# A change to a kernel

A Trainium2 kernel in raw Bass. Each change is traced through the code before it is run; then its result is given, and at the end why.

## The inputs

From the reference program:

~~~python
D_MODEL = 1024
BATCH = 1
SEQ = 512
DEPTH = 2
CHUNK = 64
Q_BLOCK = 128
HEAD_DIM = 64
A_HEADS = D_MODEL // HEAD_DIM
A_KV_HEADS = 4
IDX_HEADS = 8
IDX_DIM = 64
TOPK_MAX = 256
B_HEADS = D_MODEL // HEAD_DIM
D_FF = 4 * D_MODEL
ROPE_THETA = 10000.0
EPS = 1e-6
N_A = DEPTH // 2
N_B = DEPTH - N_A
A_Q = A_HEADS * HEAD_DIM
A_KV = A_KV_HEADS * HEAD_DIM
A_QI = IDX_HEADS * IDX_DIM
A_IN = A_Q + 2 * A_KV + A_QI + IDX_DIM + IDX_HEADS
A_SPLITS = [A_Q, A_Q + A_KV, A_Q + 2 * A_KV, A_Q + 2 * A_KV + A_QI, A_Q + 2 * A_KV + A_QI + IDX_DIM]
B_QK = B_HEADS * HEAD_DIM
B_KV_IN = 2 * B_QK + B_HEADS
N_MIXERS = 2
N_ATTN_LAYERS = (DEPTH + N_MIXERS - 1) // N_MIXERS
N_GMLP_LAYERS = DEPTH // N_MIXERS
N_HEADS = D_MODEL // HEAD_DIM
N_KV_HEADS = N_HEADS // 4
KV_GROUP = N_HEADS // N_KV_HEADS
Q_WIDTH = N_HEADS * HEAD_DIM
KV_WIDTH = N_KV_HEADS * HEAD_DIM
QKV_WIDTH = Q_WIDTH + 2 * KV_WIDTH
ROPE_PAIRS_AXIS = HEAD_DIM // 4
GRID_W = 64
GMLP_FFN = 6 * D_MODEL
N_MOD = 6
def setup_inputs(seed=0):
    out = dict(first_inputs(seed))
    for name, value in second_inputs(seed + 1).items():
        if name != "x":
            out[name + "_2"] = value
    return out
def setup_inputs(seed=0):
    import zlib
    import numpy as np
    out = dict(_drawn_inputs(seed))
    spreads = {}
    factors = {'g_attn_a': 3.299,
     'g_kv': 8.0,
     'g_attn_b': 8.0,
     'g_mlp': 4.682,
     'g_final': 5.289,
     'norm1_g_2': 2.997,
     'attn_q_norm_g_2': 8.0,
     'attn_k_norm_g_2': 8.0,
     'gmlp_b_in_2': 63.414,
     'gmlp_ln_g_2': 40.637,
     'gmlp_ln_b_2': 200.0,
     'gmlp_b_s_2': 43.427,
     'norm2_g_2': 8.0}
    for name, (base, spread) in spreads.items():
        noise = np.random.default_rng([zlib.crc32(name.encode()), seed]).standard_normal(out[name].shape)
        drawn = base * np.exp(spread * noise) if base else spread * noise
        out[name] = __import__('jax').numpy.asarray(drawn.astype(out[name].dtype))
    for name, factor in factors.items():
        out[name] = (out[name] * factor).astype(out[name].dtype)
    return out
~~~

## The kernel

This version passes the check below. Parts that the changes do not touch are left out, as marked.

~~~python
from contextlib import ExitStack
import numpy as np
import concourse.bass as bass
from concourse import mybir
ALU = mybir.AluOpType
ACT_F = mybir.ActivationFunctionType
F32 = mybir.dt.float32
F32R = mybir.dt.float32r
P = 128
S = 512
D = 1024
NT = S // P
KC = D // P
UC = 256
EPS = 1e-6
BIG = 1e30
USED = -3e38
SHUT = -1e38
STAGE = 99
class Engine:
    def __init__(self, sem):
        self.sem, self.count, self.seen, self.eng = sem, 0, {}, None
    def wait(self, waits):
        for sem, value in flat(waits):
            if self.seen.get(sem.name, 0) < value:
                self.seen[sem.name] = value
                self.eng.wait_ge(sem, value)
    def __call__(self, issue, *waits, inc=True):
        self.wait(waits)
        done = issue(self.eng)
        if not inc:
            return None
        done.then_inc(self.sem, 1)
        self.count += 1
        return (self.sem, self.count)
    def last(self):
        return (self.sem, self.count)
class Loader(Engine):
    def __init__(self):
        self.at, self.seen, self.eng = {}, {}, None
    def load(self, sem, issue, *waits):
        self.wait(waits)
        issue(self.eng).then_inc(sem, 16)
        self.at[sem.name] = self.at.get(sem.name, 0) + 16
        return (sem, self.at[sem.name])
def flat(waits):
    for w in waits:
        if w is None:
            continue
        if isinstance(w, tuple) and len(w) == 2 and isinstance(w[1], int):
            yield w
        else:
            yield from flat(w)
class Buf:
    def __init__(self, ap, free=()):
        self.ap, self.ready, self.free = ap, [], list(free)
class Split:
    def __init__(self, hi, lo, free=()):
        self.hi, self.lo = hi, lo
        self.ready = [[] for _ in range(KC)]
        self.free = list(free)
def program(nc, t, consts, out):
    with ExitStack() as ctx:
        PE, ACT, DVE, POOL = (Engine(ctx.enter_context(nc.semaphore(n))) for n in ("pe", "act", "dve", "pool"))
        SP, ACTQ = Loader(), Loader()
        for engine, issuer in ((PE, nc.tensor), (ACT, nc.scalar), (DVE, nc.vector), (POOL, nc.gpsimd), (SP, nc.sync), (ACTQ, nc.scalar)):
            engine.eng = issuer
        body(nc, ctx, t, consts, out, PE, ACT, DVE, POOL, SP, ACTQ)
def body(nc, ctx, t, consts, out, PE, ACT, DVE, POOL, SP, ACTQ):
    def sem(name):
        return ctx.enter_context(nc.semaphore(name))
    def sb(name, shape, dt=F32, stack=ctx):
        return stack.enter_context(nc.sbuf_tensor(name, shape, dt))
    banks = [Buf(ctx.enter_context(nc.psum_tensor(f"bank{i}", [P, 512], F32))) for i in range(8)]
    HT = sb("HT", [P, KC, S])
    h_ready = [[] for _ in range(KC)]
    X = Split(sb("Xhi", [P, KC, S], F32R), sb("Xlo", [P, KC, S], F32R))
    NRAW, NSP = 2, 2
# ... lines 79 to 85 left out
    rstd = Buf(sb("rstd", [P, S]))
# ... lines 87 to 99 left out
    MOD = [sb(f"MOD{i}", [P, 48]) for i in range(2)]
    GM = sb("GM", [P, 4, KC])
# ... lines 102 to 109 left out
    def scratch():
        b = tmp[tmp_at[0] % len(tmp)]
        tmp_at[0] += 1
        return b
    held_at = [0]
    def hold():
        b = held[held_at[0] % len(held)]
        held_at[0] += 1
        return b
    later = []
    def defer(n, fn):
        later.append([n, fn])
    def tick(force=False):
        for item in later:
            item[0] -= 1
        while True:
            due = [item for item in later if force or item[0] <= 0]
            if not due:
                return
            later.remove(due[0])
            due[0][1]()
    s_const = sem("const_in")
    def const(dst, name):
        src = consts[name]
        return SP.load(s_const, lambda e, dst=dst, src=src: e.dma_start(dst, src))
# ... lines 135 to 140 left out
    def phase_end():
        return [PE.last(), ACT.last(), DVE.last(), POOL.last()]
    def block_of(w, r0, c0, n):
        return w[r0:r0 + D, c0:c0 + n].rearrange("(c p) n -> p c n", p=P)
    plan = []
    def plan_cols(name, w, c0, n, r0=0):
        for c in range(c0, c0 + n, UC):
            k = min(UC, c0 + n - c)
            plan.append((name, block_of(w, r0, c, k), k))
# ... lines 150 to 152 left out
        def up_g(g):
            plan_cols(name + "u", up, g * D, D)
        def down_g(g):
            plan_cols(name + "d", down, 0, D, r0=g * D)
# ... lines 157 to 197 left out
    def load_next():
        n = loaded[0]
        if n >= len(plan):
            return
        name, src, k = plan[n]
        k = UC if name == "ada" else k
        place = raw[n % NRAW]
        loads[n] = SP.load(raw_sem[n % NRAW], lambda e, place=place, src=src, k=k: e.dma_start(place.ap[:, :, 0:k], src), place.free)
        place.free = []
        loaded[0] += 1
# ... lines 208 to 239 left out
        place.free = [tok]
        a.ready = [tok]
        def sums():
            b = banks[7]
            for j in range(2):
                m = PE(lambda e, j=j: e.matmul(b.ap[:, j:j + 1], a.ap[:, j * P:(j + 1) * P], ones[:, 0:1], start=True, stop=True),
                       a.ready, b.free)
            a.free = [m]
            d = DVE(lambda e: e.tensor_tensor(MOD[layer][:, col:col + 2], b.ap[:, 0:2],
                                              V2[:, layer * 48 + col:layer * 48 + col + 2], ALU.add), m, v2_ready)
            b.free = [d]
            mod_ready[layer] = [d]
        defer(3, sums)
    current = []
    def unit(name):
        while used[0] not in splits:
            if plan[used[0]][0] == "ada" and used[0] < split_at[0]:
                used[0] += 1
                continue
            split_next()
        n = used[0]
        used[0] += 1
        got, slot, ready = splits.pop(n)
        assert got == name, (got, name)
        return slot, ready
    gb = [0]
    def gemm_bank():
        b = banks[gb[0] % 4]
        gb[0] += 1
        return b
    def gemm_fm(name, x, n_cols, evac, first=False):
        at = 0
        if first:
            gemm_fm_first(name, x, evac)
            at = UC
        while at < n_cols:
            slot, ready = unit(name)
            split_next()
            k = min(UC, n_cols - at)
            for j in range(0, k, P):
                m_cols = min(P, k - j)
                b = gemm_bank()
                n = 0
                for c in range(KC):
                    for w, v in ((whi, x.hi), (whi, x.lo), (wlo, x.hi)):
                        m = PE(lambda e, w=w, v=v, c=c, j=j, n=n, b=b, m_cols=m_cols: e.matmul(
                            b.ap[0:m_cols, :], w[slot][:, c, j:j + m_cols], v[:, c, :], start=(n == 0), stop=(n == 3 * KC - 1)),
                            ready[c], b.free, x.ready[c], inc=(n == 3 * KC - 1))
                        n += 1
                x.free = [m]
                wfree[slot] = [m]
                tick()
                evac((at + j) // P, b, m)
            at += k
    def gemm_fm_first(name, x, evac):
        slot, ready = unit(name)
        split_next()
        pair = [gemm_bank(), gemm_bank()]
        for c in range(KC):
            for j, b in enumerate(pair):
                for n, (w, v) in enumerate(((whi, x.hi), (whi, x.lo), (wlo, x.hi))):
                    m = PE(lambda e: e.matmul(b.ap[:], w[slot][:, c, j * P:(j + 1) * P], v[:, c, :],
                                              start=(c == 0 and n == 0), stop=(c == KC - 1 and n == 2)),
                           ready[c], b.free, x.ready[c], inc=(c == KC - 1 and n == 2))
                    if m:
                        b.ready = [m]
        x.free = [m]
        wfree[slot] = [m]
        for j, b in enumerate(pair):
            tick()
            evac(j, b, b.ready)
    def gemm_tm(name, x, n_cols, evac):
        at = 0
        while at < n_cols:
            slot, ready = unit(name)
            split_next()
            k = min(UC, n_cols - at)
            for i in range(NT):
                b = gemm_bank()
                n = 0
                for c in range(KC):
                    for v, w in ((x.hi, whi), (x.hi, wlo), (x.lo, whi)):
                        m = PE(lambda e, w=w, v=v, c=c, i=i, n=n, b=b, k=k: e.matmul(
                            b.ap[:, 0:k], v[:, c, i * P:(i + 1) * P], w[slot][:, c, 0:k], start=(n == 0), stop=(n == 3 * KC - 1)),
                            ready[c], b.free, x.ready[c], inc=(n == 3 * KC - 1))
                        n += 1
                x.free = [m]
                wfree[slot] = [m]
                tick()
                evac(i, at, k, b, m)
            at += k
    def square(c):
        b, q = banks[6], hold()
        a = ACT(lambda e: e.activation(q.ap[:], HT[:, c, :], ACT_F.Square), h_ready[c], q.free)
        def add():
            for i in range(NT):
                m = PE(lambda e: e.matmul(b.ap[:, i:i + 1], q.ap[:, i * P:(i + 1) * P], mean[:], start=(c == 0 and i == 0),
                                          stop=(c == KC - 1 and i == NT - 1), skip_group_check=True), a, b.free, d_const)
            q.free = [m]
        defer(1, add)
    def mean_square():
        tick(force=True)
        b, m = banks[6], PE.last()
        a = ACT(lambda e: e.activation(rcol[:, 0:NT], b.ap[:, 0:NT], ACT_F.Sqrt, bias=eps[:, 0:1]), m)
        d = DVE(lambda e: e.reciprocal(rcol[:, NT:2 * NT], rcol[:, 0:NT]), a)
        for i in range(NT):
            m = PE(lambda e: e.matmul(b.ap[:, i * P:(i + 1) * P], rcol[:, NT + i:NT + i + 1].to_broadcast([P, P]), ident[:],
                                      start=True, stop=True), a, d, i_in)
        a = ACT(lambda e: e.activation(rstd.ap[:], b.ap[:], ACT_F.Copy), m, rstd.free)
        b.free = [a]
        rstd.ready = [a]
    def normed(x, gain, shift, ready):
        def first(c):
            q = scratch()
            d = DVE(lambda e: e.scalar_tensor_tensor(q.ap[:], HT[:, c, :], gain[:, c:c + 1], rstd.ap[:], ALU.mult, ALU.mult),
                    rstd.ready, ready, q.free)
            rstd.free = [d]
            if shift is None:
                a = ACT(lambda e: e.activation(x.hi[:, c, :], q.ap[:], ACT_F.Copy), d, x.free)
            else:
                a = ACT(lambda e: e.activation(x.hi[:, c, :], q.ap[:], ACT_F.Identity, bias=shift[:, c:c + 1]), d, x.free)
            q.free = [a]
            return c, q, d, a
        def second(c, q, d, a):
            hi, lo = x.hi[:, c, :].bitcast(F32), x.lo[:, c, :]
            if shift is not None:
                p = DVE(lambda e: e.scalar_tensor_tensor(lo, q.ap[:], shift[:, c:c + 1], hi, ALU.add, ALU.subtract), a)
            elif c % 3 == 1:
                p = POOL(lambda e: e.tensor_tensor(lo, q.ap[:], hi, ALU.subtract), d, a)
            else:
                p = DVE(lambda e: e.tensor_tensor(lo, q.ap[:], hi, ALU.subtract), a)
            q.free = [p]
            x.ready[c] = [a, p]
        behind = None
        for c in range(KC):
            now = first(c)
            if behind:
                second(*behind)
            behind = now
        second(*behind)
    def add_to_h(o, b, m, gate=None, ready=(), last=True):
        if gate is None:
            d = DVE(lambda e: e.tensor_tensor(HT[:, o, :], b.ap[:], HT[:, o, :], ALU.add), m, h_ready[o])
        else:
            d = DVE(lambda e: e.scalar_tensor_tensor(HT[:, o, :], b.ap[:], gate[:, o:o + 1], HT[:, o, :], ALU.mult, ALU.add), m, h_ready[o], ready)
        b.free = [d]
        h_ready[o] = [d]
        if last:
            square(o)
    def mlp(name, gate=None, ready=()):
        with ExitStack() as region:
            free = phase_end()
            H = [Split(sb(f"{name}Hhi{i}", [P, KC, S], F32R, region), sb(f"{name}Hlo{i}", [P, KC, S], F32R, region), free) for i in range(2)]
            def up(g):
                h = H[g % 2]
                write_after = list(h.free)
                def evac(o, b, m):
                    q, r = scratch(), scratch()
                    a = ACT(lambda e: e.activation(q.ap[:], b.ap[:], ACT_F.Relu), m, q.free)
                    b.free = [a]
                    a2 = ACT(lambda e: e.activation(h.hi[:, o, :], q.ap[:], ACT_F.Square), a, write_after)
                    d = DVE(lambda e: e.tensor_tensor(r.ap[:], q.ap[:], q.ap[:], ALU.mult), a, r.free)
                    q.free = [a2, d]
                    d = DVE(lambda e: e.tensor_tensor(h.lo[:, o, :], r.ap[:], h.hi[:, o, :].bitcast(F32), ALU.subtract), a2, d, write_after)
                    r.free = [d]
                    h.ready[o] = [a2, d]
                gemm_fm(name + "u", X, D, evac, first=(g == 0))
            def down(g):
                gemm_fm(name + "d", H[g % 2], D, lambda o, b, m: add_to_h(o, b, m, gate, ready, g == 3 and name != "m3"))
            for f, g in ((up, 0), (up, 1), (down, 0), (up, 2), (down, 1), (up, 3), (down, 2), (down, 3)):
                f(g)
    rb = [0]
    def rotate(src, ready, p, rows, done):
        b, CS = banks[4], rope[0]
        rb[0] += 1
        m = PE(lambda e: e.matmul(b.ap[0:rows, :], perm[p][0:rows, 0:rows], src.ap[0:rows, :], start=True, stop=True), ready, b.free, c_ready)
        r = scratch()
        d = DVE(lambda e: e.tensor_tensor(r.ap[0:rows, :], b.ap[0:rows, :], CS.ap[0:rows, 1, :], ALU.mult), m, r.free, CS.ready)
        b.free = [d]
        q = POOL(lambda e: e.tensor_tensor(src.ap[0:rows, :], src.ap[0:rows, :], CS.ap[0:rows, 0, :], ALU.mult), m, ready, CS.ready)
        d = done(src, r, [d, q])
        src.free, r.free = [d], [d]
    def add_into(dst, ready_list, on=None):
        def done(x1, x2, ready):
            d = (on or DVE)(lambda e: e.tensor_tensor(dst, x1.ap[:], x2.ap[:], ALU.add), ready)
            ready_list.append(d)
            return d
        return done
    def add_twice(dsts, ready_list):
        def done(x1, x2, ready):
            for i, dst in enumerate(dsts):
                for half in range(2):
                    d = DVE(lambda e, i=i, half=half, dst=dst: e.tensor_tensor(
                        dst[64 * half:64 * half + 64, :], x1.ap[64 * i:64 * i + 64, :], x2.ap[64 * i:64 * i + 64, :], ALU.add), ready)
            ready_list.append(d)
            return d
        return done
    def copy_out(b, m, rows=P):
        q = hold()
        a = ACT(lambda e: e.activation(q.ap[0:rows, :], b.ap[0:rows, :], ACT_F.Copy), m, q.free)
        b.free = [a]
        return q, a
    def attention(heads_q, heads_k, heads_v, mask, width, extra, ready, x, PB, PT):
        scale = 0.125
        steps = [(h, i) for h in range(16) for i in range(NT)]
        prob = {}
        write_after = list(x.free)
        def scores(n):
            h, i = steps[n]
            w = width(i)
            b, pb, st = banks[n % 3], PB[n % len(PB)], stat[n % len(stat)]
            q, k = heads_q(h, i), heads_k(h, w)
            e2 = extra(h, i, w) if extra else None
            m = PE(lambda e: e.matmul(b.ap[:, 0:w], q, k, start=True, stop=e2 is None), ready, b.free)
            if e2:
                l2, r2, tok = e2
                m = PE(lambda e: e.matmul(b.ap[:, 0:w], l2, r2, start=False, stop=True), tok)
                extra_free(h, m)
            mk = mask(i, w) if mask else None
            if mk is not None:
                d = DVE(lambda e: e.tensor_tensor_reduce(pb.ap[:, 0:w], b.ap[:, 0:w], mk, -scale, 3e38, ALU.add, ALU.min, st.ap[:, 0:1]),
                        m, pb.free, st.free)
            else:
                d = DVE(lambda e: e.tensor_scalar(pb.ap[:, 0:w], b.ap[:, 0:w], -scale, None, ALU.mult, ALU.min, accum_out=st.ap[:, 0:1]),
                        m, pb.free, st.free)
            b.free = [d]
            a = ACT(lambda e: e.activation(pb.ap[:, 0:w], pb.ap[:, 0:w], ACT_F.Exp, bias=st.ap[:, 0:1], scale=-1.0, accum_out=st.ap[:, 1:2]), d)
            prob[n] = a
        def divide(n):
            w = width(steps[n][1])
            pb, st = PB[n % len(PB)], stat[n % len(stat)]
            d = DVE(lambda e: e.reciprocal(st.ap[:, 2:3], st.ap[:, 1:2]), prob[n])
            g = DVE(lambda e: e.tensor_scalar(pb.ap[:, 0:w], pb.ap[:, 0:w], st.ap[:, 2:3], None, ALU.mult), d)
            st.free = [g]
            prob[n] = g
        def turn(n):
            h, i = steps[n]
            w = width(i)
            b, pb, pt = banks[(3, 4, 7)[n % 3]], PB[n % len(PB)], PT[h % 2]
            for j in range(0, w, P):
                m = PE(lambda e, j=j: e.transpose(b.ap[:, j:j + P], pb.ap[:, j:j + P], ident[:]), prob[n], b.free)
            pb.free = [m]
            dst = pt.ap[:, 0:w // P, i * P:(i + 1) * P]
            src = b.ap[:, 0:w].rearrange("p (j q) -> p j q", q=P)
            if n % 2:
                v = ACT(lambda e: e.activation(dst, src, ACT_F.Copy), m, pt.free)
            else:
                v = DVE(lambda e: e.tensor_copy(dst, src), m, pt.free)
            b.free = [v]
            if i == 0:
                pt.ready = []
            pt.ready.append(v)
        def values(h):
            b, pt = banks[5 + (h // 2) % 2], PT[h % 2]
            o = 64 * (h % 2)
            full = width(0) == S
            for j in range(NT):
                q0 = 0 if full else j * P
                v = heads_v(h, j)
                m = PE(lambda e, j=j, q0=q0, v=v: e.matmul(b.ap[o:o + 64, q0:S], v, pt.ap[:, j, q0:S], start=(j == 0), stop=(j == NT - 1)),
                       pt.ready, b.free)
            pt.free = [m]
            if h % 2:
                c = h // 2
                a = ACT(lambda e: e.activation(x.hi[:, c, :], b.ap[:], ACT_F.Copy), m, write_after)
                d = DVE(lambda e: e.tensor_tensor(x.lo[:, c, :], b.ap[:], x.hi[:, c, :].bitcast(F32), ALU.subtract), a)
                b.free = [d]
                x.ready[c] = [a, d]
        LAG = 4
        for n in range(len(steps) + LAG + 3):
            if LAG <= n < len(steps) + LAG:
                turn(n - LAG)
            if n < len(steps):
                scores(n)
            if 1 <= n < len(steps) + 1:
                divide(n - 1)
            if n >= LAG + 5 - 1 and (n - LAG - 4) % NT == 0:
                values((n - LAG - 4) // NT)
        values(15)
    extra_hook = [None]
    def extra_free(h, m):
        extra_hook[0](h, m)
    with ExitStack() as region:
        XT = sb("XT", [P, NT, D], F32, region)
        R1 = sb("R1", [114, P], F32, region)
        R2 = sb("R2", [96, P], F32, region)
        s_x = [sem(f"x_in{i}") for i in range(NT)]
        xin = [SP.load(s_x[i], lambda e, i=i: e.dma_start(XT[:, i, :], t["x"][0, i * P:(i + 1) * P, :])) for i in range(NT)]
        row = 0
        VEC = {}
        for name, src, n in (
            ("g_attn_a", t["g_attn_a"][0], 8), ("g_kv", t["g_kv"], 8), ("g_attn_b", t["g_attn_b"][0], 8),
            ("g_mlp0", t["g_mlp"][0], 8), ("g_mlp1", t["g_mlp"][1], 8), ("g_final", t["g_final"], 8),
            ("n1_0", t["norm1_g_2"][0], 8), ("n1_1", t["norm1_g_2"][1], 8), ("n2_0", t["norm2_g_2"][0], 8),
            ("n2_1", t["norm2_g_2"][1], 8), ("c", t["c_2"][0], 8), ("b_in", t["gmlp_b_in_2"][0, 0:3072], 24),
        ):
            v = ACTQ.load(s_vec, lambda e, row=row, n=n, src=src: e.dma_start(R1[row:row + n, :], src.rearrange("(r k) -> r k", k=P)))
            VEC[name] = V1[:, row:row + n]
            row += n
        for name, src in (("qg", t["attn_q_norm_g_2"]), ("kg", t["attn_k_norm_g_2"])):
            for half in range(2):
                v = ACTQ.load(s_vec, lambda e, row=row, half=half, src=src: e.dma_start(R1[row:row + 1, 64 * half:64 * half + 64], src))
            VEC[name] = V1[:, row:row + 1]
            row += 1
        for i in range(2):
            v = ACTQ.load(s_vec, lambda e, i=i: e.dma_start(R2[48 * i:48 * i + 48, :], t["ada_b_2"][i].rearrange("(r k) -> r k", k=P)))
        vec_in = ACTQ.load(s_vec, lambda e: e.dma_start(bf[:], t["b_f"].partition_broadcast(P)))
        for _ in range(NRAW):
# ... lines 548 to 552 left out
        for c in range(KC):
# ... lines 554 to 556 left out
            if c % 2:
                v = DVE(lambda e, c=c, b=b: e.tensor_copy(HT[:, c, :], b.ap[:]), m)
            else:
                v = ACT(lambda e, c=c, b=b: e.activation(HT[:, c, :], b.ap[:], ACT_F.Copy), m)
            b.free = [v]
            h_ready[c] = [v]
            tick()
            square(c)
        split_next()
        b = banks[4]
        m = PE(lambda e: e.transpose(b.ap[:, 0:114], R1[:], ident[0:114, 0:114]), vec_in)
        d = DVE(lambda e: e.tensor_copy(V1[:], b.ap[:, 0:114]), m)
        b.free = [d]
        v1_ready = [d]
        b = banks[5]
        m = PE(lambda e: e.transpose(b.ap[:, 0:96], R2[:], ident[0:96, 0:96]), vec_in)
        d = DVE(lambda e: e.tensor_copy(V2[:], b.ap[:, 0:96]), m)
        b.free = [d]
        v2_ready.append(d)
        mean_square()
        normed(X, VEC["g_attn_a"], None, [v1_ready, h_ready])
        a = ACT(lambda e: e.activation(cond[:, 0, :], VEC["c"], ACT_F.Exp, scale=-1.0), v1_ready)
        d = DVE(lambda e: e.tensor_scalar(cond[:, 0, :], cond[:, 0, :], 1.0, None, ALU.add), a)
        d = DVE(lambda e: e.reciprocal(cond[:, 1, :], cond[:, 0, :]), d)
        d = DVE(lambda e: e.tensor_tensor(cond[:, 2, :], cond[:, 1, :], VEC["c"], ALU.mult), d)
        cond_ready.append(d)
    s_rope = sem("rope_in")
    with ExitStack() as region:
        free = phase_end()
        Q = sb("QA", [P, KC, S], F32, region)
        K2 = [sb(f"KA{i}", [P, S], F32, region) for i in range(4)]
        V = sb("VA", [P, NT, 256], F32, region)
        PB = [Buf(sb(f"PA{i}", [P, S], F32, region), free) for i in range(5)]
        PT = [Buf(sb(f"PTA{i}", [P, NT, S], F32, region), free) for i in range(2)]
        QI = sb("QI", [P, 4, S], F32, region)
        KI = sb("KI", [P, S], F32, region)
        WI = sb("WI", [P, NT, 8], F32, region)
        SC = [Buf(sb(f"SC{i}", [P, S], F32, region), free) for i in range(3)]
        SC2 = Buf(sb("SCW", [P, S], F32, region), free)
        top = Buf(sb("top", [P, 8], F32, region), free)
        M = [sb(f"MA{i}", [P, (i + 1) * P], F32, region) for i in range(NT)]
        rope[0] = Buf(sb("rope_a", [P, 2, S], F32, region))
        rope[0].ready = [SP.load(s_rope, lambda e: e.dma_start(rope[0].ap[:], consts["rope_a"]))]
        i_ready, a_ready = [free], []
        DVE(lambda e: e.memset(M[0][:], 0.0), free)
        mask_ready = [DVE(lambda e: e.memset(M[0][0:64, 64:128], -BIG), DVE.last())]
        def evac_qi(o, b, m):
            q, a = copy_out(b, m)
            defer(1, lambda: rotate(q, a, 0, P, add_into(QI[:, o, :], i_ready)))
        DVE(lambda e: e.memset(top.ap[:], 0.0), free)
        gemm_fm("qi", X, 512, evac_qi, first=True)
        def evac_ki(o, b, m):
            q, a = copy_out(b, m, 72)
            bw = banks[6]
            def finish():
                for i in range(NT):
                    mt = PE(lambda e, i=i: e.transpose(bw.ap[:, 8 * i:8 * i + 8], q.ap[64:72, i * P:(i + 1) * P], ident[64:72, 64:72]), a, bw.free)
                w = DVE(lambda e: e.tensor_scalar(WI[:], bw.ap[:, 0:32].rearrange("p (i h) -> p i h", h=8),
                                                  8 ** -0.5 * 64 ** -0.5, None, ALU.mult), mt)
                bw.free = [w]
                i_ready.append(w)
                rotate(q, [a, mt], 0, 64, lambda x1, x2, rdy: ki_add(x1, x2, rdy))
            def ki_add(x1, x2, rdy):
                for half in range(2):
                    d = DVE(lambda e, half=half: e.tensor_tensor(KI[64 * half:64 * half + 64, :], x1.ap[0:64, :], x2.ap[0:64, :], ALU.add), rdy)
                i_ready.append(d)
                return d
            defer(1, finish)
        gemm_fm("ki", X, 72, evac_ki)
        def evac_qa(o, b, m):
            q, a = copy_out(b, m)
            defer(1, lambda: rotate(q, a, 0, P, add_into(Q[:, o, :], a_ready, POOL)))
            select_some(9)
        def select():
            for i in range(1, NT):
                w = (i + 1) * P
                s = SC[i - 1]
                for h in range(8):
                    b = banks[5 + h % 3]
                    o = 64 * (h % 2)
                    m = PE(lambda e, h=h, o=o, i=i, w=w: e.matmul(b.ap[:, 0:w], QI[o:o + 64, h // 2, i * P:(i + 1) * P], KI[o:o + 64, 0:w],
                                                         start=True, stop=True), i_ready, b.free)
                    q = scratch()
                    a = ACT(lambda e, q=q, w=w: e.activation(q.ap[:, 0:w], b.ap[:, 0:w], ACT_F.Relu), m, q.free)
                    b.free = [a]
                    if h == 0:
                        d = DVE(lambda e, q=q, i=i, h=h, w=w, s=s: e.tensor_scalar(s.ap[:, 0:w], q.ap[:, 0:w], WI[:, i, h:h + 1], None, ALU.mult), a, s.free)
                    else:
                        d = DVE(lambda e, q=q, i=i, h=h, w=w, s=s: e.scalar_tensor_tensor(
                            s.ap[:, 0:w], q.ap[:, 0:w], WI[:, i, h:h + 1], s.ap[:, 0:w], ALU.mult, ALU.add), a, d)
                    q.free = [d]
                    yield
                d = DVE(lambda e, s=s, w=w: e.memset(s.ap[0:64, w - 64:w], SHUT), d)
                x1, x2 = s, SC2
                for _ in range(16):
                    d = DVE(lambda e, x1=x1, w=w: e.max(top.ap[:], x1.ap[:, 0:w]), d)
                    d = DVE(lambda e, x1=x1, x2=x2, w=w: e.match_replace(x2.ap[:, 0:w], top.ap[:], x1.ap[:, 0:w], USED), d)
                    x1, x2 = x2, x1
                    yield
                    yield
                d = DVE(lambda e, i=i, w=w, x1=x1: e.tensor_scalar(M[i][:], x1.ap[:, 0:w], USED, -BIG, ALU.not_equal, ALU.mult), d, free)
                mask_ready[:] = [d]
                yield
        selecting = [None]
        def select_some(n):
            if selecting[0] is None:
                selecting[0] = select()
            for _ in range(n):
                next(selecting[0], None)
        gemm_fm("qa", X, 1024, evac_qa)
        def evac_ka(o, b, m):
            q, a = copy_out(b, m)
            defer(1, lambda: rotate(q, a, 0, P, add_twice([K2[2 * o], K2[2 * o + 1]], a_ready)))
            select_some(9)
        gemm_fm("ka", X, 256, evac_ka)
        def evac_va(i, at, k, b, m):
            a = ACT(lambda e: e.activation(V[:, i, at:at + k], b.ap[:, 0:k], ACT_F.Copy), m, free)
            b.free = [a]
            a_ready.append(a)
            select_some(5)
        gemm_tm("va", X, 256, evac_va)
        tick(force=True)
        select_some(1000)
        attention(
            lambda h, i: Q[64 * (h % 2):64 * (h % 2) + 64, h // 2, i * P:(i + 1) * P],
            lambda h, w: K2[h // 4][64 * (h % 2):64 * (h % 2) + 64, 0:w],
            lambda h, j: V[:, j, 64 * (h // 4):64 * (h // 4) + 64],
            lambda i, w: M[i][:, 0:w], lambda i: (i + 1) * P, None, [a_ready, mask_ready], X, PB, PT)
        gemm_fm("oa", X, 1024, lambda o, b, m: add_to_h(o, b, m))
        tick(force=True)
        end_of_a = phase_end()
    if STAGE >= 2:
        mean_square()
        normed(X, VEC["g_mlp0"], None, [v1_ready, h_ready])
        mlp("m0")
        tick(force=True)
    if STAGE >= 3:
        with ExitStack() as region:
            mean_square()
            free = phase_end()
            Q = sb("QB", [P, KC, S], F32, region)
            K = sb("KB", [P, KC, S], F32, region)
            V = sb("VB", [P, NT, D], F32, region)
            PB = [Buf(sb(f"PBB{i}", [P, S], F32, region), free) for i in range(5)]
            PT = [Buf(sb(f"PTB{i}", [P, NT, S], F32, region), free) for i in range(2)]
            tsum = sb("tsum", [P, S], F32, region)
            LF = sb("LF", [P, 4, NT * 16], F32, region)
            CK = sb("CK", [P, S], F32, region)
            CQ = sb("CQ", [P, S], F32, region)
            MH = [Buf(sb(f"MH{i}", [P, S], F32, region), free) for i in range(2)]
            s_tsum = sem("tsum_in")
            tri = sb("tri", [P, S], F32, region)
            SP.load(s_tsum, lambda e: e.dma_start(tri[:], consts["tri"]), end_of_a)
            tsum_in = SP.load(s_tsum, lambda e: e.dma_start(tsum[:], consts["tsum"]), end_of_a)
            normed(X, VEC["g_kv"], None, [v1_ready, h_ready])
            POOL(lambda e: e.memset(CK[:], 0.0), free, POOL.last())
            for o in (32, 96):
                POOL(lambda e: e.memset(CK[o:o + 16, :], 1.0), POOL.last())
            POOL(lambda e: e.memset(CQ[:], 0.0), POOL.last())
            for o in (0, 64):
                c_set = POOL(lambda e: e.memset(CQ[o:o + 16, :], 1.0), POOL.last())
            POOL.wait([c_set])
            f_ready, b_ready = [], [free]
            def evac_f(i, at, k, b, m):
                d = DVE(lambda e: e.tensor_tensor(LF[:, 0, 16 * i:16 * i + 16], b.ap[:, 0:16], bf[:], ALU.add), m, free)
                b.free = [d]
                f_ready.append(d)
            gemm_tm("fb", X, 16, evac_f)
            d0 = DVE(lambda e: e.tensor_scalar(LF[:, 1, :], LF[:, 0, :], 0.0, None, ALU.min), f_ready)
            a = ACT(lambda e: e.activation(LF[:, 2, :], LF[:, 0, :], ACT_F.Abs), f_ready)
            a = ACT(lambda e: e.activation(LF[:, 3, :], LF[:, 2, :], ACT_F.Exp, scale=-1.0), a)
# ... lines 728 to 730 left out
            def running_sum():
                b = banks[6]
                for i in range(NT):
                    m = PE(lambda e, i=i: e.matmul(b.ap[0:16, P * i:S], LF[:, 0, 16 * i:16 * i + 16], tsum[:, 0:S - P * i],
                                                   start=(i == 0), stop=(i == NT - 1)), d_lf, tsum_in, b.free)
                for o in (32, 96):
                    a = ACT(lambda e: e.activation(CQ[o:o + 16, :], b.ap[0:16, :], ACT_F.Copy, scale=8.0), m, c_set)
                for o in (0, 64):
                    d = DVE(lambda e: e.tensor_scalar(CK[o:o + 16, :], b.ap[0:16, :], -8.0, None, ALU.mult), m, a)
                b.free = [d]
                b_ready.extend([a, d])
            defer(1, running_sum)
            def keep(dst):
                def evac(o, b, m):
                    a = ACT(lambda e: e.activation(dst[:, o, :], b.ap[:], ACT_F.Copy), m, free)
                    b.free = [a]
                    b_ready.append(a)
                return evac
            gemm_fm("kb", X, 1024, keep(K))
            def evac_vb(i, at, k, b, m):
                a = ACT(lambda e: e.activation(V[:, i, at:at + k], b.ap[:, 0:k], ACT_F.Copy), m, free)
                b.free = [a]
                b_ready.append(a)
            gemm_tm("vb", X, 1024, evac_vb)
            normed(X, VEC["g_attn_b"], None, [v1_ready, h_ready])
            gemm_fm("qb", X, 1024, keep(Q), first=True)
            tick(force=True)
            def decay(h, i, w):
                mh, o = MH[h % 2], 64 * (h % 2)
                if i == 0:
                    g = POOL(lambda e: e.tensor_scalar(mh.ap[:], CK[:], one_hot[:, h:h + 1], None, ALU.mult), b_ready, mh.free, c_ready)
                    mh.ready = [g]
                    mh.free = []
                return CQ[o:o + 48, i * P:(i + 1) * P], mh.ap[o:o + 48, 0:w], mh.ready
            def used_decay(h, m):
                MH[h % 2].free = [m]
            extra_hook[0] = used_decay
            attention(
                lambda h, i: Q[64 * (h % 2):64 * (h % 2) + 64, h // 2, i * P:(i + 1) * P],
                lambda h, w: K[64 * (h % 2):64 * (h % 2) + 64, h // 2, 0:w],
                lambda h, j: V[:, j, 64 * h:64 * h + 64],
                lambda i, w: tri[:, 384 - i * P:384 - i * P + w], lambda i: (i + 1) * P, decay, [b_ready, tsum_in], X, PB, PT)
            gemm_fm("ob", X, 1024, lambda o, b, m: add_to_h(o, b, m))
            tick(force=True)
    if STAGE >= 4:
        mean_square()
        normed(X, VEC["g_mlp1"], None, [v1_ready, h_ready])
        mlp("m1")
        tick(force=True)
        mean_square()
        for c in range(KC):
            d = DVE(lambda e, c=c: e.scalar_tensor_tensor(HT[:, c, :], HT[:, c, :], VEC["g_final"][:, c:c + 1], rstd.ap[:], ALU.mult, ALU.mult),
                    rstd.ready, v1_ready, h_ready[c])
            h_ready[c] = [d]
            tick()
            square(c)
        rstd.free = [d]
    gm_ready = []
    def mod_gains(layer):
        for k, norm in ((0, "n1"), (1, "n2")):
            sc = MOD[layer][:, 8 + 24 * k:16 + 24 * k]
            d = DVE(lambda e, sc=sc, k=k, norm=norm: e.scalar_tensor_tensor(GM[:, 2 * layer + k, :], sc, 1.0, VEC[f"{norm}_{layer}"], ALU.add, ALU.mult),
                    mod_ready[layer], v1_ready)
        gm_ready[:] = [d]
    def mod(layer, k):
        return MOD[layer][:, 8 * k:8 * k + 8]
    if STAGE >= 5:
        mod_gains(0)
        mod_gains(1)
        mean_square()
        normed(X, GM[:, 0, :], mod(0, 0), [gm_ready, h_ready])
        with ExitStack() as region:
            free = phase_end()
            rope[0] = Buf(sb("rope_b", [P, 2, S], F32, region))
            rope[0].ready = [SP.load(s_rope, lambda e: e.dma_start(rope[0].ap[:], consts["rope_b"]), free)]
            Q = sb("QC", [P, KC, S], F32, region)
            K2 = [sb(f"KC{i}", [P, S], F32, region) for i in range(4)]
            V = sb("VC", [P, NT, 256], F32, region)
            PB = [Buf(sb(f"PC{i}", [P, S], F32, region), free) for i in range(5)]
            PT = [Buf(sb(f"PTC{i}", [P, NT, S], F32, region), free) for i in range(2)]
            a_ready = [free]
            def head_norm(gain, done):
                def evac(o, b, m):
                    q, a = copy_out(b, m)
                    def norm():
                        r = scratch()
                        s = ACT(lambda e: e.activation(r.ap[:], q.ap[:], ACT_F.Square), a, r.free)
                        bm = banks[6]
                        mm = PE(lambda e: e.matmul(bm.ap[:], head_mean[:], r.ap[:], start=True, stop=True), s, bm.free)
                        s = ACT(lambda e: e.activation(r.ap[:], bm.ap[:], ACT_F.Sqrt, bias=eps[:, 0:1]), mm)
                        bm.free = [s]
                        d = DVE(lambda e: e.reciprocal(r.ap[:], r.ap[:]), s)
                        d = DVE(lambda e: e.scalar_tensor_tensor(q.ap[:], q.ap[:], gain, r.ap[:], ALU.mult, ALU.mult), d)
                        r.free = [d]
                        defer(1, lambda: rotate(q, d, 1, P, done(o)))
                    defer(1, norm)
                return evac
            gemm_fm("kc", X, 256, head_norm(VEC["kg"], lambda o: add_twice([K2[2 * o], K2[2 * o + 1]], a_ready)), first=True)
            def evac_vc(i, at, k, b, m):
                a = ACT(lambda e: e.activation(V[:, i, at:at + k], b.ap[:, 0:k], ACT_F.Copy), m, free)
                b.free = [a]
                a_ready.append(a)
            gemm_tm("vc", X, 256, evac_vc)
            gemm_fm("qc", X, 1024, head_norm(VEC["qg"], lambda o: add_into(Q[:, o, :], a_ready)))
            tick(force=True)
            attention(
                lambda h, i: Q[64 * (h % 2):64 * (h % 2) + 64, h // 2, i * P:(i + 1) * P],
                lambda h, w: K2[h // 4][64 * (h % 2):64 * (h % 2) + 64, 0:w],
                lambda h, j: V[:, j, 64 * (h // 4):64 * (h // 4) + 64],
                None, lambda i: S, None, a_ready, X, PB, PT)
            gemm_fm("oc", X, 1024, lambda o, b, m: add_to_h(o, b, m, mod(0, 2)))
            tick(force=True)
    if STAGE >= 6:
        mean_square()
        normed(X, GM[:, 1, :], mod(0, 3), [gm_ready, h_ready])
        mlp("m2", mod(0, 5))
        tick(force=True)
    if STAGE >= 7:
        mean_square()
        normed(X, GM[:, 2, :], mod(1, 0), [gm_ready, h_ready])
        with ExitStack() as region:
            free = phase_end()
            VT = sb("VT", [P, NT, 3072], F32, region)
# ... lines 854 to 856 left out
            with ExitStack() as sub:
# ... lines 858 to 865 left out
                def turn_ws(k):
# ... lines 867 to 870 left out
                    def turn_now():
                        b = banks[4 + k % 2]
                        for g in range(4):
                            m = PE(lambda e: e.transpose(b.ap[:, g * P:(g + 1) * P], w.ap[:, g * P:(g + 1) * P], ident[:]), ld, b.free)
                        w.free = [m]
                        d = DVE(lambda e: e.tensor_copy(wsT[:, 4 * k:4 * k + 4, :].rearrange("p g q -> p (g q)"), b.ap[:]), m, free)
                        b.free = [d]
                        turned.append(d)
                    defer(6, turn_now)
                for k in range(4):
                    defer(4 + 8 * k, lambda k=k: turn_ws(k))
                v_ready = [[] for _ in range(NT)]
                def evac_gv(i, at, k, b, m):
                    d = DVE(lambda e: e.tensor_tensor(VT[:, i, at:at + k], b.ap[:, 0:k], row_a.ap[:, at:at + k], ALU.add), m, row_a.ready)
                    b.free = [d]
                    a = ACT(lambda e: e.activation(VT[:, i, at:at + k], VT[:, i, at:at + k], ACT_F.Gelu), d)
                    v_ready[i].append(a)
                    if at % 512:
                        s = DVE(lambda e, f=at // 512: e.bn_stats(bst[:, i, f, :], VT[:, i, 512 * f:512 * f + 512]), v_ready[i])
                        v_ready[i] = [s]
                gemm_tm("gv", X, 3072, evac_gv)
                row_a.ready = [SP.load(s_a, lambda e: e.dma_start(row_a.ap[:], t["gmlp_ln_b_2"][0].partition_broadcast(P)), DVE.last())]
                for i in range(NT):
                    d = DVE(lambda e, i=i: e.bn_aggr(mv[:, i, :], bst[:, i, :, :]), v_ready[i])
# ... lines 895 to 906 left out
            Y = Split(sb("Yhi", [P, KC, S], F32R, region), sb("Ylo", [P, KC, S], F32R, region), free)
# ... lines 908 to 930 left out
                def evac_gu(o, b, m, g=g, write_after=write_after):
                    q = hold()
                    j = 8 * g + o
                    a = ACT(lambda e: e.activation(q.ap[:], b.ap[:], ACT_F.Gelu, bias=VEC["b_in"][:, j:j + 1]), m, q.free)
                    b.free = [a]
                    defer(2, lambda: mix(j, q, a, write_after))
# ... lines 937 to 946 left out
    with ExitStack() as region:
        free = phase_end()
        O = sb("O", [P, NT, D], F32, region)
# ... lines 950 to 965 left out
def shape_constants():
# ... lines 967 to 971 left out
    rope_a = np.stack([np.tile(c, (4, 1)), np.concatenate([-s, s, -s, s])], 1)
# ... lines 973 to 988 left out
    one_hot = np.tile(np.eye(32, 16, dtype=f), (4, 1))
# ... lines 990 to 994 left out
def kernel(**inputs):
# ... lines 996 to 1001 left out
    for name in inputs:
        a = _np.ascontiguousarray(inputs[name])
        arrays[f"in_{name}"] = a
        t[name] = nc.dram_tensor(f"in_{name}", a.shape, _mybir.dt.from_np(a.dtype), kind="ExternalInput").ap()
    for name, a in shape_constants().items():
        a = _np.ascontiguousarray(a)
        arrays[f"const_{name}"] = a
        consts[name] = nc.dram_tensor(f"const_{name}", a.shape, _mybir.dt.from_np(a.dtype), kind="ExternalInput").ap()
    out = nc.dram_tensor("out_0", (1, S, D), F32, kind="ExternalOutput").ap()
# ... lines 1011 to 1014 left out
~~~

## The check

Each version is built for the chip and then run in the instruction-level simulator with its race detector on. The run must end, and the outputs must be finite and agree with the reference within bounds. A version can fail by a data race, a semaphore race, a deadlock, NaN or inf, wrong values, a read of memory that it has not written, or a refusal by the build. The simulator fills memory that was never written with NaN and refuses most reads of bytes that still belong to an earlier tile.

## Change 1, to the kernel above

~~~diff
--- before.py
+++ after.py
@@ -347,13 +347,15 @@
                                       start=True, stop=True), a, d, i_in)
         a = ACT(lambda e: e.activation(rstd.ap[:], b.ap[:], ACT_F.Copy), m, rstd.free)
         b.free = [a]
+        b.ready = [m]
         rstd.ready = [a]
-    def normed(x, gain, shift, ready):
+    def normed(x, gain, shift, ready, fresh=True):
         def first(c):
             q = scratch()
-            d = DVE(lambda e: e.scalar_tensor_tensor(q.ap[:], HT[:, c, :], gain[:, c:c + 1], rstd.ap[:], ALU.mult, ALU.mult),
-                    rstd.ready, ready, q.free)
-            rstd.free = [d]
+            r = banks[6] if c < 2 and fresh else rstd
+            d = DVE(lambda e: e.scalar_tensor_tensor(q.ap[:], HT[:, c, :], gain[:, c:c + 1], r.ap[:], ALU.mult, ALU.mult),
+                    r.ready, ready, q.free)
+            r.free = r.free + [d] if r is banks[6] else [d]
             if shift is None:
                 a = ACT(lambda e: e.activation(x.hi[:, c, :], q.ap[:], ACT_F.Copy), d, x.free)
             else:
@@ -439,9 +441,14 @@
         a = ACT(lambda e: e.activation(q.ap[0:rows, :], b.ap[0:rows, :], ACT_F.Copy), m, q.free)
         b.free = [a]
         return q, a
-    def attention(heads_q, heads_k, heads_v, mask, width, extra, ready, x, PB, PT):
+    LAG = 4
+    mask_ready = {}
+    def attention(heads_q, heads_k, heads_v, mask, width, extra, ready, x, PB, PT, steps=None, between=None):
         scale = 0.125
-        steps = [(h, i) for h in range(16) for i in range(NT)]
+        steps = steps or [(h, i) for h in range(16) for i in range(NT)]
+        first_of = [steps.index((h, 0)) for h in range(16)] + [len(steps) + 8] * 2
+        last_of = [max(n for n, s in enumerate(steps) if s[0] == h) for h in range(16)]
+        values_at = {LAG + min(last_of[h] + 2, first_of[h + 2] - 1): h for h in range(16)}
         prob = {}
         write_after = list(x.free)
         def scores(n):
@@ -451,6 +458,7 @@
             q, k = heads_q(h, i), heads_k(h, w)
             e2 = extra(h, i, w) if extra else None
             m = PE(lambda e: e.matmul(b.ap[:, 0:w], q, k, start=True, stop=e2 is None), ready, b.free)
+            seen = mask_ready.get(i) if mask else None
             if e2:
                 l2, r2, tok = e2
                 m = PE(lambda e: e.matmul(b.ap[:, 0:w], l2, r2, start=False, stop=True), tok)
@@ -458,7 +466,7 @@
             mk = mask(i, w) if mask else None
             if mk is not None:
                 d = DVE(lambda e: e.tensor_tensor_reduce(pb.ap[:, 0:w], b.ap[:, 0:w], mk, -scale, 3e38, ALU.add, ALU.min, st.ap[:, 0:1]),
-                        m, pb.free, st.free)
+                        m, seen, pb.free, st.free)
             else:
                 d = DVE(lambda e: e.tensor_scalar(pb.ap[:, 0:w], b.ap[:, 0:w], -scale, None, ALU.mult, ALU.min, accum_out=st.ap[:, 0:1]),
                         m, pb.free, st.free)
@@ -481,7 +489,7 @@
             pb.free = [m]
             dst = pt.ap[:, 0:w // P, i * P:(i + 1) * P]
             src = b.ap[:, 0:w].rearrange("p (j q) -> p j q", q=P)
-            if n % 2:
+            if n % 4:
                 v = ACT(lambda e: e.activation(dst, src, ACT_F.Copy), m, pt.free)
             else:
                 v = DVE(lambda e: e.tensor_copy(dst, src), m, pt.free)
@@ -505,17 +513,17 @@
                 d = DVE(lambda e: e.tensor_tensor(x.lo[:, c, :], b.ap[:], x.hi[:, c, :].bitcast(F32), ALU.subtract), a)
                 b.free = [d]
                 x.ready[c] = [a, d]
-        LAG = 4
-        for n in range(len(steps) + LAG + 3):
+        for n in range(len(steps) + LAG + 2):
             if LAG <= n < len(steps) + LAG:
                 turn(n - LAG)
             if n < len(steps):
+                if between:
+                    between(n)
                 scores(n)
             if 1 <= n < len(steps) + 1:
                 divide(n - 1)
-            if n >= LAG + 5 - 1 and (n - LAG - 4) % NT == 0:
-                values((n - LAG - 4) // NT)
-        values(15)
+            if n in values_at:
+                values(values_at[n])
     extra_hook = [None]
     def extra_free(h, m):
         extra_hook[0](h, m)
@@ -599,7 +607,7 @@
         rope[0].ready = [SP.load(s_rope, lambda e: e.dma_start(rope[0].ap[:], consts["rope_a"]))]
         i_ready, a_ready = [free], []
         DVE(lambda e: e.memset(M[0][:], 0.0), free)
-        mask_ready = [DVE(lambda e: e.memset(M[0][0:64, 64:128], -BIG), DVE.last())]
+        mask_ready[0] = [DVE(lambda e: e.memset(M[0][0:64, 64:128], -BIG), DVE.last())]
         def evac_qi(o, b, m):
             q, a = copy_out(b, m)
             defer(1, lambda: rotate(q, a, 0, P, add_into(QI[:, o, :], i_ready)))
@@ -626,7 +634,7 @@
         def evac_qa(o, b, m):
             q, a = copy_out(b, m)
             defer(1, lambda: rotate(q, a, 0, P, add_into(Q[:, o, :], a_ready, POOL)))
-            select_some(9)
+            select_some(4.6)
         def select():
             for i in range(1, NT):
                 w = (i + 1) * P
@@ -645,43 +653,47 @@
                         d = DVE(lambda e, q=q, i=i, h=h, w=w, s=s: e.scalar_tensor_tensor(
                             s.ap[:, 0:w], q.ap[:, 0:w], WI[:, i, h:h + 1], s.ap[:, 0:w], ALU.mult, ALU.add), a, d)
                     q.free = [d]
-                    yield
+                    yield 0.25 + w / 1200
                 d = DVE(lambda e, s=s, w=w: e.memset(s.ap[0:64, w - 64:w], SHUT), d)
                 x1, x2 = s, SC2
                 for _ in range(16):
                     d = DVE(lambda e, x1=x1, w=w: e.max(top.ap[:], x1.ap[:, 0:w]), d)
                     d = DVE(lambda e, x1=x1, x2=x2, w=w: e.match_replace(x2.ap[:, 0:w], top.ap[:], x1.ap[:, 0:w], USED), d)
                     x1, x2 = x2, x1
-                    yield
-                    yield
+                    yield 0.26 + w / 426
                 d = DVE(lambda e, i=i, w=w, x1=x1: e.tensor_scalar(M[i][:], x1.ap[:, 0:w], USED, -BIG, ALU.not_equal, ALU.mult), d, free)
-                mask_ready[:] = [d]
-                yield
+                mask_ready[i] = [d]
+                yield 0.3
         selecting = [None]
-        def select_some(n):
+        def select_some(share=1e9, until=None):
             if selecting[0] is None:
                 selecting[0] = select()
-            for _ in range(n):
-                next(selecting[0], None)
+            while share > 0 and until not in mask_ready:
+                cost = next(selecting[0], None)
+                if cost is None:
+                    return
+                share -= cost
         gemm_fm("qa", X, 1024, evac_qa)
         def evac_ka(o, b, m):
             q, a = copy_out(b, m)
             defer(1, lambda: rotate(q, a, 0, P, add_twice([K2[2 * o], K2[2 * o + 1]], a_ready)))
-            select_some(9)
+            select_some(2.6)
         gemm_fm("ka", X, 256, evac_ka)
         def evac_va(i, at, k, b, m):
             a = ACT(lambda e: e.activation(V[:, i, at:at + k], b.ap[:, 0:k], ACT_F.Copy), m, free)
             b.free = [a]
             a_ready.append(a)
-            select_some(5)
+            select_some(2.6)
         gemm_tm("va", X, 256, evac_va)
         tick(force=True)
-        select_some(1000)
+        select_some(until=2)
         attention(
             lambda h, i: Q[64 * (h % 2):64 * (h % 2) + 64, h // 2, i * P:(i + 1) * P],
             lambda h, w: K2[h // 4][64 * (h % 2):64 * (h % 2) + 64, 0:w],
             lambda h, j: V[:, j, 64 * (h // 4):64 * (h // 4) + 64],
-            lambda i, w: M[i][:, 0:w], lambda i: (i + 1) * P, None, [a_ready, mask_ready], X, PB, PT)
+            lambda i, w: M[i][:, 0:w], lambda i: (i + 1) * P, None, a_ready, X, PB, PT,
+            [(0, 0), (0, 1), (0, 2), (1, 0), (1, 1), (1, 2), (0, 3), (1, 3)] + [(h, i) for h in range(2, 16) for i in range(NT)],
+            lambda n: select_some(2.0) if n < 6 else select_some())
         gemm_fm("oa", X, 1024, lambda o, b, m: add_to_h(o, b, m))
         tick(force=True)
         end_of_a = phase_end()
@@ -704,6 +716,7 @@
             CK = sb("CK", [P, S], F32, region)
             CQ = sb("CQ", [P, S], F32, region)
             MH = [Buf(sb(f"MH{i}", [P, S], F32, region), free) for i in range(2)]
+            mask_ready.clear()
             s_tsum = sem("tsum_in")
             tri = sb("tri", [P, S], F32, region)
             SP.load(s_tsum, lambda e: e.dma_start(tri[:], consts["tri"]), end_of_a)
@@ -752,7 +765,7 @@
                 b.free = [a]
                 b_ready.append(a)
             gemm_tm("vb", X, 1024, evac_vb)
-            normed(X, VEC["g_attn_b"], None, [v1_ready, h_ready])
+            normed(X, VEC["g_attn_b"], None, [v1_ready, h_ready], fresh=False)
             gemm_fm("qb", X, 1024, keep(Q), first=True)
             tick(force=True)
             def decay(h, i, w):
@@ -822,7 +835,7 @@
                         d = DVE(lambda e: e.reciprocal(r.ap[:], r.ap[:]), s)
                         d = DVE(lambda e: e.scalar_tensor_tensor(q.ap[:], q.ap[:], gain, r.ap[:], ALU.mult, ALU.mult), d)
                         r.free = [d]
-                        defer(1, lambda: rotate(q, d, 1, P, done(o)))
+                        defer(2, lambda: rotate(q, d, 1, P, done(o)))
                     defer(1, norm)
                 return evac
             gemm_fm("kc", X, 256, head_norm(VEC["kg"], lambda o: add_twice([K2[2 * o], K2[2 * o + 1]], a_ready)), first=True)
~~~

### Trace

**1. The hunks in order.**
- `mean_square`: bank 6 gets `b.ready = [m]`.
- `normed`: new argument `fresh`. For c = 0, 1 the third operand comes from bank 6 instead of `rstd`, and the free lists change.
- `attention`: new `steps` and `between`, a shared `LAG`, a `mask_ready` dictionary and a `values_at` table. The wait `seen` goes on the DVE reduce.
- `turn`: ACT takes the copy where `n % 4` is non-zero.
- Attention loop: one trip shorter, with the final `values(15)` removed.
- Selection: yields become costs, `select_some` takes `share` and `until`, and heads 0 and 1 are reordered.
- Block B: `mask_ready.clear()` and `fresh=False`.
- `head_norm`: rotation is deferred by 2 instead of 1.

**2. Bank 6 contents.** `mean_square` writes all 512 columns with four matmuls of 128 columns, the last being `m`. ACT copies them to `rstd`. DVE for c = 0 waits on `r.ready`, which is `[m]`. PE completes matmuls in program order, per the Trainium skill's TensorE page, so `m` covers all four. The values equal those in `rstd`. The operand set is one PSUM tensor, one SBUF tensor and a pointer scalar, which is legal for VectorE.

**3. Is bank 6 overwritten before c = 1 reads it?** `r.free = r.free + [d]` makes the list [a, d0, d1]. The later users `square`, `evac_ki`, `select`, `running_sum`, `values` and the `head_norm` matmul all wait on `b.free`. No `tick` falls between any printed `mean_square()` and its fresh `normed`. The second `normed` of block B follows `running_sum`, which does overwrite the bank, and it passes `fresh=False`. Contents are safe. `rstd.free` ends as the c = 7 read, and DVE reads precede it in order.

**4. Do ACT and DVE read bank 6 together?** ACT's copy waits on `m`, and DVE's c = 0 also waits only on `m` plus older tokens. Nothing orders the two reads. The Trainium skill's PSUM page says two engines on one bank and quadrant collide on hardware, reads against reads included. That is a true hazard of the silicon. As a data race over bytes it is absent, because neither access writes. The check is the simulator's race detector, and no printed line shows whether it counts two reads. `running_sum` orders its ACT and DVE reads with `m, a`, but that wait is also what lets `b.free = [d]` stand for both, so it decides nothing. This remains an open risk.

**5. `values_at` for default steps.** For head h, `last_of` = 4h+3 and `first_of[h+2] - 1` = 4h+7, so the key is 4 + 4h+5 = 4h+9. Head 0 falls at n = 9, head 7 at 37, head 15 at 69. For head 15 the padded value 72 − 1 = 71 does not bind. `range(64 + 4 + 2)` ends at 69, so head 15 runs. Head h+2 first turns at n = 4h+12, after `values(h)` has set `pt.free`.

**6. `values_at` for the new steps of A.** Head 0 is at indices 0, 1, 2, 6; head 1 at 3, 4, 5, 7; head 2 at 8 to 11. Head 0: 4 + min(8, 7) = 11. Head 1: 4 + min(9, 11) = 13. Head 2: 4 + min(13, 15) = 17. The keys are distinct. (0,3) is turned at n = 10 and (1,3) at n = 11, before their values. (2,0) is turned at n = 12, after `values(0)`. `pt.ready` resets at indices 0 and 3, on different PT buffers. All 64 pairs are present.

**7. Are the masks written before they are read?** `select_some(until=2)` runs until key 2 exists, so M[1] and M[2] are issued. Index 2 reads M[2], and `seen` holds its DVE token. The first i = 3 is index 6, and `between(6)` calls `select_some()` with share 1e9 before `scores(6)`. By then the generator is drained and key 3 is set. M[0] has key 0 from the memset. `None not in mask_ready` is true, so share-only calls stop on cost. The mask wait removed from PE is replaced on DVE, the engine that reads M. After `clear()`, block B gets None for `seen`, and `tri` stays covered through PE's `tsum_in`.

**8. Selection interleaved with attention.** `select` uses banks 5, 6, 7, `turn` uses 3, 4, 7, and `scores` uses 0 to 2. At n = 6, `turn(2)` writes bank 7 and stores `b.free = [v]`; the select matmuls were all issued before attention began. Selection ends at n = 4, before `values(0)` at n = 11 opens bank 5, so no select matmul lands between the two halves of a head pair. SC, SC2 and `top` stay chained by the generator's own `d`. Every wait names an increment issued earlier in the single Python order, so no cycle of waits forms.

**9. PB reuse.** Index n uses PB[n % 5]. Index n−5 was turned at trip n−1 and left `pb.free = [m]`. For n = 8, PB[3] was last index 3, turned at trip 7. Closed by `m, seen, pb.free, st.free`.

**10. The ACT share in `turn`.** Either engine waits on `m` and `pt.free`, `b.free` takes its token, and `pt.ready` collects all four. The fp32 PSUM reads and SBUF writes are legal on both.

**11. Does `defer(2)` overrun the held buffers?** Evac t holds q_t, norm runs at tick t+1, and rotate now runs at tick t+3 instead of t+2. Holds at t, t+1 and t+2 coexist. The hold at t+3 comes after the rotate, because `tick()` precedes `evac`. Three buffers are needed where two were before. The lines sizing `held` are left out, so a pool of two would be overwritten and nothing printed decides it. The force tick before attention still drains norm and then rotate, so `a_ready` is complete.

**12. Weighing.** Tables, masks, bank lists and contents all close. Two points stay open: the read beside a read on bank 6, which is a hazard on the chip but no conflicting write, and the unseen size of `held`. The riskiest access that does close is the i = 3 mask read, guarded by the `select_some` calls up to n = 6 and `seen`. The forecast is a pass, with a bank conflict report as the main alternative.

Verdict before the run: it passes the check (chance of passing: 70 in 100).

### Result

The version failed with a data race.

~~~text
PsumBankConflict: PSUM bank conflict (core 0): DVE READ(bank6) and the earlier Activation READ(bank6) both use PSUM bank 6, partitions 0-31, and nothing orders them: the earlier instruction is Activation instruction #35 and engine DVE is only synchronized with Activation instructions through #34.
Prior Instruction I-221 : ACT Activation wait:S[pe]>=70 out=[dt.float32@rstd_set:[[512, 128], [1, 512]]] in=[dt.float32@bank6_set:[[512, 128], [1, 512]], 0, 1, 0] func=ActivationFunctionType.Copy  update:S[act]++1
Current Instruction I-224 : DVE TensorScalarPtr wait:S[dve]>=8 out=[dt.float32@tmp0_set:[[512, 128], [1, 512]]] in=[dt.float32@HT_set:[[4096, 128], [1, 512]], dt.float32@V1_set:[[114, 128], [1, 1]], dt.float32@bank6_set:[[512, 128], [1, 512]]] op0=AluOpType.mult reverse0=False op1=AluOpType.mult reverse1=False apply_transpose=False is_tensor_scalar_addr=False is_scalar_tensor_tensor=True is_tensor_tensor_scan=False negate_second_output=False  update:S[dve]++1
~~~

## Trying a fix

Step 4 found this: Activation #35 (I-221) is the `rstd` copy, DVE I-224 the c = 0 read; DVE has synchronized only through #34, the `Sqrt`. `b.ready = [m]` set it off. Copying after both direct reads orders the engines and keeps DVE's head start.

~~~diff
--- before.py
+++ after.py
@@ -346,7 +346,9 @@
             m = PE(lambda e: e.matmul(b.ap[:, i * P:(i + 1) * P], rcol[:, NT + i:NT + i + 1].to_broadcast([P, P]), ident[:],
                                       start=True, stop=True), a, d, i_in)
-        a = ACT(lambda e: e.activation(rstd.ap[:], b.ap[:], ACT_F.Copy), m, rstd.free)
+        b.ready = [m]
+    def copy_rstd(*waits):
+        b = banks[6]
+        a = ACT(lambda e: e.activation(rstd.ap[:], b.ap[:], ACT_F.Copy), b.ready, rstd.free, waits)
         b.free = [a]
-        b.ready = [m]
         rstd.ready = [a]
     def normed(x, gain, shift, ready, fresh=True):
@@ -357,4 +359,6 @@
                     r.ready, ready, q.free)
             r.free = r.free + [d] if r is banks[6] else [d]
+            if c == 1 and fresh:
+                copy_rstd(d)
             if shift is None:
                 a = ACT(lambda e: e.activation(x.hi[:, c, :], q.ap[:], ACT_F.Copy), d, x.free)
@@ -792,4 +796,5 @@
         tick(force=True)
         mean_square()
+        copy_rstd()
         for c in range(KC):
             d = DVE(lambda e, c=c: e.scalar_tensor_tensor(HT[:, c, :], HT[:, c, :], VEC["g_final"][:, c:c + 1], rstd.ap[:], ALU.mult, ALU.mult),
~~~

The copy waits on the c = 1 read, which follows c = 0 on DVE; c = 2 waits on the copy. Its token frees bank 6 after all three reads. The g_final loop has no direct read and copies at once. A left-out caller that reads `rstd` straight after `mean_square` would see old values, which looks unlikely. The three buffers that `defer(2)` needs from `held` remain the larger risk, since its size is left out. Chance of passing: 77 in 100.

The patched version passed the check.

The pass confirms that the missing order between the two reads of bank 6 was the fault, and the patch cures it; the patched version was not run on a chip. DVE still reads the bank for c = 0 and c = 1, but the copy no longer overlaps those reads, and c = 2 waits on the later copy. The `copy_rstd()` hunk before the g_final loop was not tested alone. The forecast guessed at left-out callers and the size of `held`.

## Why change 1 failed

The deciding rule is in the Trainium skill's PSUM page: ScalarE and VectorE may not access one bank and quadrant at the same time, reads against reads included. The bytes do not conflict; the accesses do.

Before the change, DVE read only `rstd` there and waited on `rstd.ready`, the copy's own token.

A chip is exposed too. In runs built so that the two engines' accesses overlap, the page measured ScalarE-read with VectorE-read raising `PSUM_COLLISION` on every execute, and colliding readers mostly got wrong data. This kernel on a chip: not run.

The trace in hindsight. Step 4 found the pair. Its sentence "As a data race over bytes it is absent, because neither access writes." is true, but the rule goes by bank and quadrant, not by bytes. It left open that the checker might ignore two reads, although the page it cites counts reads against reads. The forecast of step 12 is what proved false: it put a pass ahead of a hazard that both engines' shared wait on `m` leaves unordered on every schedule.

Step 4 also dismissed `running_sum`. Its DVE reads wait on `m, a`, and `values` likewise makes its DVE read of the bank wait on the ACT copy's `a`. The kernel orders ACT and DVE reads of one bank in both places, and the change broke that habit.

Step 11's count is right: the rotation now runs at tick t+3, so three held buffers overlap. The patched version keeps `defer(2, ...)` and passes, so that open point was no fault in the check. The recounted keys of steps 5 and 6 (69 for head 15; 11, 13 and 17) stand.

To carry over. When a change lets two of TensorE, ScalarE and VectorE use one PSUM bank and quadrant, check that the waits order one access after the other, directly or through a chain. A wait that both share on an earlier matmul orders neither, and two reads already conflict.
